# A change to a kernel

A Trainium2 kernel in Tile for eight cores. Each change is traced through the code before it is run; then its result is given, and at the end why.

## The reference

~~~python
import math
import jax, jax.numpy as jnp
from jax import lax
import numpy as np
D_MODEL = 1024
BATCH = 1
SEQ = 256
DEPTH = 2
MLA_HEADS = 8
MLA_NOPE = 64
MLA_ROPE = 32
MLA_QK = MLA_NOPE + MLA_ROPE
MLA_V = 64
Q_LORA = 384
KV_LORA = 256
ROPE_THETA = 10000.0
Q_BLOCK = 128
MLA_WIDTH = MLA_HEADS * MLA_V
HG_HEADS = 4
HG_DK = 128
HG_DV = 128
HG_CHUNK = 32
HG_KW = HG_HEADS * HG_DK
HG_WIDTH = HG_HEADS * HG_DV
D_FF = -(-8 * D_MODEL // (3 * 256)) * 256
NORM_EPS = 1e-6
IN_SPLITS = (Q_LORA, KV_LORA, MLA_ROPE, HG_KW, HG_KW, HG_WIDTH, HG_WIDTH, D_MODEL, D_MODEL)
D_IN = sum(IN_SPLITS)
kernel_name = "hybrid_mla_hgrn2_gated_merge"
def rms_norm(x, g):
    xf = x.astype(jnp.float32)
    y = xf * lax.rsqrt(jnp.mean(xf * xf, axis=-1, keepdims=True) + NORM_EPS)
    return (y * g.astype(jnp.float32)).astype(x.dtype)
def rope_tables(seq):
    pos = jnp.arange(seq, dtype=jnp.float32)
    inv_freq = 1.0 / (ROPE_THETA ** (jnp.arange(0, MLA_ROPE, 2, dtype=jnp.float32) / MLA_ROPE))
    ang = pos[:, None] * inv_freq[None, :]
    return jnp.cos(ang), jnp.sin(ang)
def apply_rope(x, cos, sin):
    half = x.shape[-1] // 2
    xf = x.astype(jnp.float32)
    x1, x2 = xf[..., :half], xf[..., half:]
    return jnp.concatenate([x1 * cos - x2 * sin, x1 * sin + x2 * cos], axis=-1).astype(x.dtype)
def mla_mixer(c_q, c_kv, k_pe, norm_cq, w_uq, norm_ckv, w_ukv, q_norm, k_norm, cos, sin):
    B, T, _ = c_q.shape
    q = (rms_norm(c_q, norm_cq) @ w_uq).reshape(B, T, MLA_HEADS, MLA_QK)
    kv = (rms_norm(c_kv, norm_ckv) @ w_ukv).reshape(B, T, MLA_HEADS, MLA_NOPE + MLA_V)
    k_nope, v = kv[..., :MLA_NOPE], kv[..., MLA_NOPE:]
    k = jnp.concatenate([k_nope, jnp.broadcast_to(k_pe[:, :, None, :], (B, T, MLA_HEADS, MLA_ROPE))], axis=-1)
    q = rms_norm(q, q_norm)
    k = rms_norm(k, k_norm)
    c, s = cos[:, None, :], sin[:, None, :]
    q = jnp.concatenate([q[..., :MLA_NOPE], apply_rope(q[..., MLA_NOPE:], c, s)], axis=-1)
    k = jnp.concatenate([k[..., :MLA_NOPE], apply_rope(k[..., MLA_NOPE:], c, s)], axis=-1)
    scale = MLA_QK ** -0.5
    outs = []
    for blk in range(T // Q_BLOCK):
        s0 = blk * Q_BLOCK
        s1 = s0 + Q_BLOCK
        qb, kb, vb = q[:, s0:s1], k[:, :s1], v[:, :s1]
        logits = jnp.einsum('bqhd,bkhd->bhqk', qb, kb).astype(jnp.float32) * scale
        mask = (s0 + jnp.arange(Q_BLOCK))[:, None] >= jnp.arange(s1)[None, :]
        logits = jnp.where(mask, logits, -jnp.inf)
        p = jax.nn.softmax(logits, axis=-1).astype(v.dtype)
        outs.append(jnp.einsum('bhqk,bkhd->bqhd', p, vb))
    return jnp.concatenate(outs, axis=1).reshape(B, T, MLA_WIDTH)
def hgrn2_mixer(q, f_logit, i, g, lb, out_norm):
    B, T, _ = q.shape
    N, C = T // HG_CHUNK, HG_CHUNK
    lbf = lb.astype(jnp.float32)
    log_f = jnp.logaddexp(jnp.log(lbf), jnp.log1p(-lbf) + jax.nn.log_sigmoid(f_logit.astype(jnp.float32)))
    k = -jnp.expm1(log_f)
    def to_chunks(a, d):
        return a.astype(jnp.float32).reshape(B, N, C, HG_HEADS, d).transpose(1, 0, 3, 2, 4)
    qc = to_chunks(q, HG_DK)
    kc = to_chunks(k, HG_DK)
    vc = to_chunks(i, HG_DV)
    bc = jnp.cumsum(to_chunks(log_f, HG_DK), axis=3)
    causal = jnp.arange(C)[:, None] >= jnp.arange(C)[None, :]
    def step(S, inp):
        qx, kx, vx, bx = inp
        b_last = bx[:, :, -1:, :]
        o_inter = jnp.einsum('bhck,bhkv->bhcv', qx * jnp.exp(bx), S)
        diff = bx[:, :, :, None, :] - bx[:, :, None, :, :]
        decay = jnp.exp(jnp.where(causal[:, :, None], diff, -jnp.inf))
        A = jnp.einsum('bhtk,bhsk,bhtsk->bhts', qx, kx, decay)
        o_intra = jnp.einsum('bhts,bhsv->bhtv', A, vx)
        S_new = jnp.exp(b_last[:, :, 0, :])[..., None] * S + jnp.einsum('bhsk,bhsv->bhkv', kx * jnp.exp(b_last - bx), vx)
        return S_new, o_inter + o_intra
    S0 = jnp.zeros((B, HG_HEADS, HG_DK, HG_DV), jnp.float32)
    _, o = lax.scan(step, S0, (qc, kc, vc, bc))
    o = o.transpose(1, 0, 3, 2, 4).reshape(B, T, HG_HEADS, HG_DV).astype(q.dtype)
    o = rms_norm(o, out_norm) * jax.nn.silu(g.reshape(B, T, HG_HEADS, HG_DV))
    return o.reshape(B, T, HG_WIDTH)
def setup_float32(seed: int = 0) -> dict:
    key = jax.random.key(0)
    ks = jax.random.split(key, 20)
    def w(k, shape, fan_in):
        return jax.random.normal(k, shape, jnp.float32) * fan_in ** -0.5
    def gain(k, shape):
        return 1.0 + 0.02 * jax.random.normal(k, shape, jnp.float32)
    L = DEPTH
    return {
        "x": jax.random.normal(ks[0], (BATCH, SEQ, D_MODEL), jnp.float32),
        "norm_mix": gain(ks[1], (L, D_MODEL)),
        "w_in": w(ks[2], (L, D_MODEL, D_IN), D_MODEL),
        "mla_norm_cq": gain(ks[3], (L, Q_LORA)),
        "mla_w_uq": w(ks[4], (L, Q_LORA, MLA_HEADS * MLA_QK), Q_LORA),
        "mla_norm_ckv": gain(ks[5], (L, KV_LORA)),
        "mla_w_ukv": w(ks[6], (L, KV_LORA, MLA_HEADS * (MLA_NOPE + MLA_V)), KV_LORA),
        "mla_q_norm": gain(ks[7], (L, MLA_QK)),
        "mla_k_norm": gain(ks[8], (L, MLA_QK)),
        "hg_lb_logits": 0.5 * jax.random.normal(ks[9], (L, HG_KW), jnp.float32),
        "hg_out_norm": gain(ks[10], (L, HG_DV)),
        "w_proj_a": w(ks[11], (L, MLA_WIDTH, D_MODEL), MLA_WIDTH),
        "w_proj_b": w(ks[12], (L, HG_WIDTH, D_MODEL), HG_WIDTH),
        "w_out": w(ks[13], (L, D_MODEL, D_MODEL), D_MODEL),
        "norm_ffn": gain(ks[14], (L, D_MODEL)),
        "w_gate": w(ks[15], (L, D_MODEL, D_FF), D_MODEL),
        "w_up": w(ks[16], (L, D_MODEL, D_FF), D_MODEL),
        "w_down": w(ks[17], (L, D_FF, D_MODEL), D_FF),
    }
def reference_float32(x, norm_mix, w_in, mla_norm_cq, mla_w_uq, mla_norm_ckv, mla_w_ukv, mla_q_norm, mla_k_norm,
              hg_lb_logits, hg_out_norm, w_proj_a, w_proj_b, w_out, norm_ffn, w_gate, w_up, w_down):
    T = x.shape[1]
    cos, sin = rope_tables(T)
    p = jax.nn.softmax(hg_lb_logits.astype(jnp.float32), axis=0)
    lower_bounds = jnp.maximum(jnp.cumsum(p, axis=0) - p[0:1], 0.0)
    offsets = [int(o) for o in np.cumsum(IN_SPLITS)[:-1]]
    for l in range(DEPTH):
        h = rms_norm(x, norm_mix[l])
        z = h @ w_in[l]
        c_q, c_kv, k_pe, hq, hf, hi, hg, g_a, g_b = jnp.split(z, offsets, axis=-1)
        y_a = mla_mixer(c_q, c_kv, k_pe, mla_norm_cq[l], mla_w_uq[l], mla_norm_ckv[l], mla_w_ukv[l],
                        mla_q_norm[l], mla_k_norm[l], cos, sin) @ w_proj_a[l]
        y_b = hgrn2_mixer(hq, hf, hi, hg, lower_bounds[l], hg_out_norm[l]) @ w_proj_b[l]
        y = jax.nn.sigmoid(g_a) * y_a + jax.nn.sigmoid(g_b) * y_b
        x = x + y @ w_out[l]
        h = rms_norm(x, norm_ffn[l])
        x = x + (jax.nn.silu(h @ w_gate[l]) * (h @ w_up[l])) @ w_down[l]
    return x
_drawn_inputs = setup_float32
def setup_float32(seed=0):
    import zlib
    import numpy as np
    out = dict(_drawn_inputs(seed))
    spreads = {}
    factors = {'mla_norm_cq': 8.0,
     'mla_norm_ckv': 8.0,
     'mla_q_norm': 8.0,
     'mla_k_norm': 8.0,
     'hg_out_norm': 5.457}
    for name, (base, spread) in spreads.items():
        noise = np.random.default_rng([zlib.crc32(name.encode()), seed]).standard_normal(out[name].shape)
        drawn = base * np.exp(spread * noise) if base else spread * noise
        out[name] = __import__('jax').numpy.asarray(drawn.astype(out[name].dtype))
    for name, factor in factors.items():
        out[name] = (out[name] * factor).astype(out[name].dtype)
    return out
def setup_inputs():
    return {k: jnp.asarray(v).astype(jnp.bfloat16) for k, v in setup_float32(0).items()}
def reference(**inputs):
    out = reference_float32(**{k: v.astype(jnp.float32) for k, v in inputs.items()})
    return jax.tree.map(lambda v: v.astype(jnp.bfloat16), out)
~~~

## The kernel

This version passes the check below. Parts that the changes do not touch are left out, as marked.

~~~python
import numpy as np
import ml_dtypes
import concourse.bass as bass
from concourse import mybir
FP32 = mybir.dt.float32
BF16 = mybir.dt.bfloat16
FP16 = mybir.dt.float16
AF = mybir.ActivationFunctionType
OP = mybir.AluOpType
AX = mybir.AxisListType
ALL8 = ("core_a", "core_b", "hbm")
GROUPS = [list(range(8))]
T = 256
EPS = 1e-6
O_CKV, O_KPE, O_HQ, O_HF, O_HI, O_HG, O_GA, O_GB = 384, 640, 672, 1184, 1696, 2208, 2720, 3744
FF_CHUNKS = [(0, 128), (128, 128), (256, 96)]
# ... lines 17 to 32 left out
def _tables():
    p = np.arange(128)
    ident = np.eye(128, dtype=np.float32)
    cneg = np.where(p[None, :] > p[:, None], -1e30, 0.0).astype(np.float32)
    hgm = np.zeros((128, 6, 64), np.float32)
    for l in range(6):
        h = 1 << l
        for c in range(64):
            b = c // h
            hgm[b * 2 * h:b * 2 * h + h, l, c] = 1.0
    pos = np.arange(T, dtype=np.float32)
    inv = (1.0 / (np.float32(10000.0) ** (np.arange(0, 32, 2, dtype=np.float32) / np.float32(32)))).astype(np.float32)
# ... lines 45 to 61 stand in the diff
    from contextlib import ExitStack
    with ExitStack() as es:
        sb = es.enter_context(tc.sbuf_pool(name="sb", bufs=1))
        ps = es.enter_context(tc.psum_pool(name="ps", bufs=1))
        _Kernel(tc, nc, ins, outs[0], sb, ps).run()
class _Plan:
# ... lines 68 to 73 stand in the diff
        i = len(self.tasks)
        deps = {}
        def dep(j, soft):
            deps[j] = deps.get(j, True) and soft
# ... lines 78 to 88 stand in the diff
            self.wr[k] = i
            self.rd[k] = []
        deps.pop(i, None)
        self.tasks.append([eng, dur, fn, list(deps), fill])
        return i
    def run(self):
        n = len(self.tasks)
        succ = [[] for _ in range(n)]
        for i, t in enumerate(self.tasks):
            for j in t[3]:
                succ[j].append(i)
        lp = [0.0] * n
        for i in range(n - 1, -1, -1):
            eng, dur = self.tasks[i][:2]
# ... lines 103 to 110 left out
        order = []
        while any(queue.values()):
            best = None
            for eng, q in queue.items():
# ... lines 115 to 117 left out
                t0 = min(max(ready[i], f) for i in q)
                c = [i for i in q if max(ready[i], f) <= t0]
                i = min(c, key=lambda j: j) if eng in ("W", "SP") else max(c, key=lambda j: (lp[j], -j))
                if best is None or (t0, i) < best[:2]:
                    best = (t0, i, eng)
            t0, i, eng = best
            queue[eng].remove(i)
            dur = self.tasks[i][1]
            free[eng] = t0 + dur
            order.append((t0, i))
            for j in succ[i]:
                ready[j] = max(ready[j], t0 + dur + self.lat(i, j))
                left[j] -= 1
                if not left[j]:
                    queue.setdefault(self.tasks[j][0], []).append(j)
# ... lines 133 to 160 stand in the diff
def _dv(n, k=1):
    return 69 + 1.04 * n + 57 * (k - 1)
def _av(n, sb=0):
    return 51 + 0.833 * n + 43 * sb
class _Kernel:
    def __init__(self, tc, nc, ins, out, sb, ps):
        self.tc, self.nc, self.ins, self.out, self.sb, self.psp = tc, nc, ins, out, sb, ps
        self.plan = _Plan()
        self.tiles = {}
        self.bank = [ps.tile([128, 512], FP32, name=f"bank{i}") for i in range(8)]
        self.W = [dict(), dict()]
        self.anchor = None
        self.anchors = {}
        self.plan_arrivals = []
    def T(self, name, shape, dt=FP32):
        if name not in self.tiles:
            self.tiles[name] = self.sb.tile(shape, dt, name=name)
        return self.tiles[name]
    def pe(self, dur, fn, r, w, fill=None):
        return self.plan.add("PE", dur, fn, r, w, fill)
    def filler(self, out):
        m, n = out.shape[0], out.shape[1]
        self.nc.tensor.matmul(out, lhsT=self.ones16[:, 0:m], rhs=self.ones16[:, 0:n], start=True, stop=True)
    def dv(self, dur, fn, r, w):
        return self.plan.add("DVE", dur, fn, r, w)
    def ac(self, dur, fn, r, w):
        return self.plan.add("ACT", dur, fn, r, w)
    def po(self, dur, fn, r, w):
        return self.plan.add("POOL", dur, fn, r, w)
    def tt(self, out, a, b, op=OP.mult):
        return self.nc.vector.tensor_tensor(out=out, in0=a, in1=b, op=op)
    def ts(self, out, a, s1, op0=OP.mult, s2=None, op1=None):
        if s2 is None:
            return self.nc.vector.tensor_scalar(out=out, in0=a, scalar1=s1, scalar2=None, op0=op0)
        return self.nc.vector.tensor_scalar(out=out, in0=a, scalar1=s1, scalar2=s2, op0=op0, op1=op1)
    def stt(self, out, a, s, b, op0=OP.mult, op1=OP.mult):
        return self.nc.vector.scalar_tensor_tensor(out=out, in0=a, scalar=s, in1=b, op0=op0, op1=op1)
    def act(self, out, in_, func, **kw):
        return self.nc.scalar.activation(out, in_, func, **kw)
    def mm(self, out, lhsT, rhs, start=True, stop=True, **kw):
        return self.nc.tensor.matmul(out, lhsT=lhsT, rhs=rhs, start=start, stop=stop, **kw)
    def rsqrt(self, out, in_):
        shp = list(in_.shape)
        n = int(np.prod(shp[1:]))
        mh = self.mh[:, 0:n]
        if len(shp) == 3:
            mh = mh.rearrange("p (a b) -> p a b", b=shp[2])
        self.nc.gpsimd.tensor_tensor(out=out, in0=in_, in1=mh, op=OP.pow)
    def exchange(self, nm, sends):
# ... lines 210 to 213 left out
        prev = self.plan_arrivals
        self.plan.add("POOL", 120, open_, prev, ["cc"])
        for k, (key, dst, src, pat, kind, rk, ns) in enumerate(sends):
# ... lines 217 to 222 left out
            self.plan.add("DMA", ns, lambda: None, [f"t:{nm}{k}"] + list(rk), [f"d:{nm}{k}"])
        def close():
            st["cm"].__exit__(None, None, None)
        self.plan.add("CLOSE", 0, close, [f"s:{nm}{k}" for k in range(len(sends))], ["cc", f"c:{nm}"])
        for k, s in enumerate(sends):
            self.plan.add("ARR", 0, lambda: None, [f"d:{nm}{k}"], [s[0]])
        self.plan_arrivals = [s[0] for s in sends]
    def wdma(self, ns, out, in_, key, eng=None):
        anchor = self.anchor
        def go():
            i = (eng or self.nc.sync).dma_start(out=out, in_=in_)
            if anchor is not None:
                self.tc.add_manual_dep(i.ins, self.anchors[anchor].ins.name,
                                       mybir.DependencyInfo(mybir.DependencyClass.Sync, mybir.DependencyReason.DATA),
# ... lines 237 to 243 stand in the diff
        return go
    def wz(self, l, name, cols, n):
        t = self.T(f"wz_{name}{l}", [128, 8, n], BF16)
        for i, (dst, c, w) in enumerate(cols):
            self.wdma(8 * max(w, 31) * 1.425, t[:, :, dst:dst + w],
                      self.ins["w_in"][l, :, bass.ds(c, w)].rearrange("(k p) n -> p k n", p=128), f"w:{name}{l}.{i}")
        self.W[l][name] = (t, [f"w:{name}{l}.{i}" for i in range(len(cols))])
    def lat_weights(self, l):
# ... lines 252 to 260 stand in the diff
        self.wz(l, "hq", [(0, self.h128 + O_HQ, 128)], 128)
    def v_weights(self, l):
        self.wz(l, "hi", [(0, self.oth + O_HI, 64), (64, self.c64 + O_HI, 64)], 128)
        self.wz(l, "hg", [(0, self.c64 + O_HG, 64)], 64)
    def gate_weights(self, l):
        self.wz(l, "ga", [(0, self.c128 + O_GA, 128)], 128)
        self.wz(l, "gb", [(0, self.c128 + O_GB, 128)], 128)
    def up_weights(self, l):
        nc, ins = self.nc, self.ins
        raw = self.T(f"wu{l}", [84, 8, 256], BF16)
        nc.gpsimd.memset(raw[:], 0.0)
        kv = ins["mla_w_ukv"][l].rearrange("(r p) n -> p r n", p=32)
        self.wdma(410, raw[0:48, :, 0:96], ins["mla_w_uq"][l].rearrange("(r p) n -> p r n", p=48), f"w:u{l}.0")
        self.wdma(182, raw[48:80, :, 96:160], kv[:, :, 0:64], f"w:u{l}.1")
        self.wdma(182, raw[48:80, :, 192:256], kv[:, :, 64:128], f"w:u{l}.2")
# ... lines 276 to 293 stand in the diff
                self.tt(gc[:, a], rt[:, :, 0:32], g)
                for hlf in range(2):
# ... lines 296 to 302 stand in the diff
        self.wdma(28, on[64:128, :], ins["hg_out_norm"][l].unsqueeze(1), f"w:on{l}")
        self.dv(69, lambda: self.ts(onf[64:128, :], on[64:128, :], -0.5), [f"w:on{l}"], [f"onf{l}"])
        nf, nff = self.T(f"nf{l}", [128, 1], BF16), self.T(f"nff{l}", [128, 1])
        self.wdma(56, nf[:], ins["norm_ffn"][l].unsqueeze(1), f"w:nf{l}")
        self.dv(69, lambda: nc.vector.tensor_copy(nff[:], nf[:]), [f"w:nf{l}"], [f"nff{l}"])
        W[l]["on"], W[l]["nf"] = onf, nff
        if l == 0:
            nm1, nm1f = self.T("nm1", [128, 1], BF16), self.T("nm1f", [128, 1])
            self.wdma(56, nm1[:], ins["norm_mix"][1, bass.ds(self.c128, 128)].unsqueeze(1), "w:nm1")
            self.dv(69, lambda: nc.vector.tensor_copy(nm1f[:], nm1[:]), ["w:nm1"], ["nm1f"])
            lbt, dl, th = self.T("lbt", [128, 2], BF16), self.T("dl", [128, 1]), self.T("lbth", [128, 1])
            hi, lo = self.T("lbhi", [128, 1]), self.T("lblo", [128, 1])
            self.wdma(112, lbt[:], ins["hg_lb_logits"][:, :].rearrange("l p -> p l"), "w:lbt")
            self.dv(69, lambda: self.tt(dl[:], lbt[:, 1:2], lbt[:, 0:1], OP.subtract), ["w:lbt"], ["dl"])
# ... lines 317 to 322 left out
    def proj_weights(self, l):
        ins = self.ins
        t = self.T(f"wab{l}", [128, 8, 128], BF16)
        self.wdma(728, t[64:128], ins["w_proj_b"][l].rearrange("(r p) n -> p r n", p=64), f"w:b{l}")
        self.wdma(728, t[0:64], ins["w_proj_a"][l].rearrange("(r p) n -> p r n", p=64), f"w:a{l}")
        self.W[l]["ab"] = t
        t = self.T(f"wo{l}", [128, 8, 128], BF16)
        self.wdma(1456, t[:], ins["w_out"][l].rearrange("(k p) n -> p k n", p=128), f"w:o{l}")
        self.W[l]["o"] = t
    def ffn_weights(self, l):
        ins = self.ins
        for nm, key in (("g", "w_gate"), ("up", "w_up")):
            t = self.T(f"w{nm}{l}", [128, 8, 352], BF16)
            self.wdma(2170, t[:], ins[key][l].rearrange("(k p) n -> p k n", p=128), f"w:{nm}{l}")
            self.W[l][nm] = t
        t = self.T(f"wd{l}", [128, 3, 1024], BF16)
        self.wdma(1590, t[:, 0:2, :], ins["w_down"][l, 0:256].rearrange("(k p) n -> p k n", p=128), f"w:d{l}.0")
        self.wdma(596, t[0:96, 2, :], ins["w_down"][l, 256:352], f"w:d{l}.1")
# ... lines 341 to 360 stand in the diff
        self.c48, self.c32, self.c4 = pid * 48, pid * 32, pid * 4
        self.c64, self.c128 = pid * 64, pid * 128
        self.h128 = (pid // 2) * 128
# ... lines 364 to 388 stand in the diff
        if l == 0:
            self.lat_weights(1)
    def load_in_ffn(self):
        self.anchor = "ffn0"
# ... lines 393 to 399 stand in the diff
        g = nc.gpsimd
        self.onesf = self.T("onesf", [8, 1])
        g.memset(self.onesf[:], 1.0)
        self.ones16 = self.T("ones16", [128, 256], FP16)
        g.memset(self.ones16[:], 1.0)
# ... lines 405 to 412 left out
        g.memset(self.g8[:], 96 * EPS)
    def norm_cols(self, src, rk, nm, bsrc=None):
        T_ = self.T
        m, rc, em = self.T("m" + nm, [128, 2]), self.T("rc" + nm, [128, 2]), self.T("em" + nm, [128, 2])
        if bsrc is not None:
            src = T_("ss" + nm, [128, 2])[:]
            self.dv(86, lambda: self.nc.vector.tensor_reduce(out=src, in_=bsrc[:].rearrange("p r c -> p c r"), op=OP.add, axis=AX.X),
                    rk, ["ss" + nm])
            rk = ["ss" + nm]
# ... lines 422 to 428 stand in the diff
    def norm_rows(self, rc, nm):
        r, r16 = self.T("r" + nm, [128, 256]), self.T("r16", [128, 2], FP16)
        pr = self.bank[7][:, 0:256]
        def bc():
            for j in range(2):
                self.mm(pr[:, j * 128:(j + 1) * 128], r16[:, j:j + 1].to_broadcast([128, 128]), self.ident16)
        self.pe(130, bc, ["r16", "w:ch"], ["b7"])
        self.ac(264, lambda: self.act(r[:], pr, AF.Copy), ["b7"], ["r" + nm])
        return r, pr
    def start(self):
        nc = self.nc
        ssq, junk = self.T("ssq0", [128, 2]), self.T("junk", [128, 2, 1024], BF16)
        for _ in range(8):
            self.filler(self.bank[7][:, 256:512])
        xg, xlo = self.T("xg0", [128, 8, 256], FP16), self.T("xlo", [128, 8, 256], FP16)
        self.xlo = xlo
        slots = [(1, 0), (2, 0), (3, 0), (4, 0), (5, 0), (6, 0)]
        for k in range(8):
            b, c = slots[k % 6]
            pt = self.bank[b][:].bitcast(BF16)[:, 2 * c:2 * c + 256]
            key = f"b{b}"
# ... lines 450 to 461 left out
    def mixer(self, l, xg, nm):
        nc, W = self.nc, self.W[l]
        V, g = nc.vector, nc.gpsimd
        T, tt, ts, stt, act, mm = self.T, self.tt, self.ts, self.stt, self.act, self.mm
        pe, dv, ac, po_ = self.pe, self.dv, self.ac, self.po
        B = self.bank
        hi = slice(64, 128)
        H = [slice(0, 128), slice(128, 256)]
        hp = l == 0
# ... lines 471 to 489 left out
        else:
            for h in range(2):
                pe(530, lambda h=h: zmm(zz[h], wl, xg, H[h]), wk("lat") + (X0, X1)[h], [zk[h]], zz[h])
        lat = T(f"lat{l}", [84, nl, 256], FP16)
        lsq = T("lsq", [84, 256], BF16)
        lst = T("lst", [128, 2, 2])
        gl = T(f"gr{l}", [84, 1])
        sm = B[7][:, 496:512]
        for h in range(2):
            if hp:
                ac(250, lambda h=h: act(lat[:, 0, H[h]], zz[h], AF.Copy, scale=gl[:]), [zk[h], f"gr{l}"], [f"lat.{h}"])
            else:
                dv(_dv(128, 2), lambda h=h: ts(lat[:, 0, H[h]], zz[h], gl[:]), [zk[h], f"gr{l}"], [f"lat.{h}"])
            if hp:
# ... lines 504 to 510 stand in the diff
        LST = T(f"LST{l}", [128, 8, 4])
        ns = 956 if hp else 478
        self.exchange(f"L{l}", [
            ("LAT.0", LAT[:, :, :, H[0]], lat[:, :, H[0]], "R p a f -> S p R a f", "repeat", ["lat.0"], ns),
            ("LAT.1", LAT[:, :, :, H[1]], lat[:, :, H[1]], "R p a f -> S p R a f", "repeat", ["lat.1"], ns),
            ("LST", LST[:], lst[:].rearrange("p j c -> p (j c)"), "R p f -> S p R f", "repeat", ["lst.0", "lst.1"], 46)])
        self.load_after_lat(l)
        if hp:
            rcol, mcol, emcol = self.norm_cols(T("ssq0", [128, 2])[:], ["ssq0.0", "ssq0.1"], nm)
        else:
            rcol, mcol, emcol = self.norm_cols(None, ["ST" + nm], nm, T("ST" + nm, [128, 8, 2]))
        r, rp = self.norm_rows(rcol, nm)
        rk = "r" + nm
        z1, z2, z3, zi = B[2][:, 0:256], B[3][:, 0:256], B[5][:, 0:256], B[4][:, 0:256]
        pe(900, lambda: zmm(z1, W["hf"][0], xg), XA + wk("hf"), ["b2"], z1)
        hfr, th = T("hfr", [128, 256]), T("thf", [128, 256])
# ... lines 527 to 551 left out
        po = B[3][:, 0:256]
# ... lines 553 to 641 left out
        UJ = [B[6][:, 0:256], B[0][:, 0:256]]
        ub = ["b6", "b0"]
        wu = W["u"][0]
        for j in range(2):
            def up(j=j):
# ... lines 647 to 662 left out
        for j in range(2):
            ac(_av(192), lambda j=j: act(SQ[:, j], UJ[j][:, 0:192], AF.Square), [ub[j]], [f"SQ.{j}"])
            dv(269, lambda j=j: V.tensor_reduce(out=g6[:, j].rearrange("p a b -> p (a b)"),
                                                in_=SQ[:, j].rearrange("p (g e) -> p g e", e=32), op=OP.add, axis=AX.X),
               [f"SQ.{j}"], [f"g6.{j}"])
        g8, ms = self.g8, T("ms", [128, 2, 2])
        dv(82, lambda: tt(g8[:, :, :, 0:3], g6[:], w6[:].rearrange("p j (a b) -> p j a b", b=3)), ["g6.0", "g6.1", "w6"], ["g8"])
        dv(86, lambda: V.tensor_reduce(out=ms[:], in_=g8[:], op=OP.add, axis=AX.X), ["g8"], ["ms"])
        rq, rkk, qs, ks = T("rq", [128, 2]), T("rk", [128, 2]), T("qs", [128, 2]), T("ks", [128, 2, 2])
        po_(664, lambda: self.rsqrt(rkk[:], ms[:, :, 1]), ["ms"], ["rk"])
        po_(664, lambda: self.rsqrt(rq[:], ms[:, :, 0]), ["ms"], ["rq"])
        dv(71, lambda: stt(qs[:], rq[:], SQ96, rc[:, :, 0]), ["rq", "rc"], ["qs"])
        def kscale():
            tt(ks[:, :, 0], rkk[:], rc[:, :, 1])
# ... lines 677 to 684 stand in the diff
        for j in range(2):
            ac(_av(64), lambda j=j: act(QK[:, 0, j, 0:64], UJ[j][:, 0:64], AF.Copy), [ub[j]], [f"Qn.{j}"])
        for j in range(2):
            X = UJ[j][:, 0:192].rearrange("p (a c) -> p a c", a=2)[:, :, 64:96]
            dv(135, lambda j=j, X=X: tt(RT[:, 0, j], X, gc[:, :, j]), [ub[j], f"gcs{l}.0", f"gcs{l}.1"], [f"RT0.{j}"])
            for hf in range(2):
                o = 1 - hf
                dv(102, lambda j=j, X=X, hf=hf, o=o: tt(RT[:, 1, j, :, hf * 16:hf * 16 + 16], X[:, :, o * 16:16 + o * 16],
                                                        gs[:, :, j, hf * 16:hf * 16 + 16]),
                   [ub[j], f"gcs{l}.0", f"gcs{l}.1"], [f"RT1.{j}.{hf}"])
            dv(135, lambda j=j: tt(QK[:, :, j, 64:96], RT[:, 0, j], RT[:, 1, j], OP.add),
               [f"RT0.{j}", f"RT1.{j}.0", f"RT1.{j}.1"], [f"Qp.{j}"])
            dv(135, lambda j=j: ts(QK[:, 1, j, 0:64], UJ[j][:, 96:160], ks[:, j, 0:1]), [ub[j], "ks"], [f"Kn.{j}"])
        dv(135, lambda: tt(QK[:, 1, :, 64:96], QK[:, 1, :, 64:96], ks[:, :, 1:2].to_broadcast([128, 2, 32])), ["Qp.0", "Qp.1", "ks"], ["Kp"])
        sg = {}
# ... lines 700 to 710 left out
        pt = [(B[b][0:96, 0:256] if hp else B[b][:].bitcast(FP16)[0:96, 0:256]).rearrange("p (j t) -> p j t", j=2) for b in (5, 4)]
# ... lines 712 to 733 left out
        tb = ["b5", "b4"]
# ... lines 735 to 790 left out
    def resid(self, delta, dk, gain, gk, nm):
        T = self.T
        H = [slice(0, 128), slice(128, 256)]
# ... lines 794 to 796 left out
        for h in range(2):
# ... lines 798 to 801 left out
            self.dv(160, lambda h=h: self.ts(xo[:, H[h]], xn[:, H[h]], gain[:]), [f"xn{nm}.{h}", gk], [f"xgo.{h}"])
            self.ac(200, lambda h=h: self.act(sq[:, H[h]], xn[:, H[h]], AF.Square), [f"xn{nm}.{h}"], [f"xsq.{h}"])
        if gain is None:
# ... lines 805 to 807 left out
        p1, st = self.bank[7][:, 0:2], T("st", [128, 2])
        for h in range(2):
            self.pe(40, lambda h=h: self.mm(p1[:, h:h + 1], sq[:, H[h]], self.onesb[:]), [f"xsq.{h}"], ["b7"])
        self.dv(70, lambda: self.nc.vector.tensor_copy(st[:], p1), ["b7"], ["st"])
        XG, ST = T("XG" + nm[0], [128, 8, 256], FP16), T("ST" + nm, [128, 8, 2])
        self.exchange("X" + nm, [
            (f"XG{nm}.{h}", XG[:, :, H[h]], xo[:, H[h]], "R p f -> S p R f", "repeat", [f"xgo.{h}"], 728) for h in range(2)] + [
# ... lines 815 to 878 stand in the diff
        for h in range(2):
            def total(h=h):
                for R in range(8):
                    mm(pr[h], self.ident16, RV[:, h, R, :], R == 0, R == 7)
            self.pe(530, total, [f"RV.{h}"], [f"b{2 + h}"], pr[h])
        return self.resid(pr, ["b2", "b3"], T("nm1f", [128, 1]) if l == 0 else None, "nm1f", f"f{l}")
    def finish(self, xb):
        nc, T = self.nc, self.T
        FO, fo = T("FO", [128, 2, 8, 128], BF16), T("fo", [128, 2, 128], BF16)
        pt = [self.bank[b][:].bitcast(BF16)[:, 0:128] for b in (4, 5)]
        for j in range(2):
            self.pe(70, lambda j=j: nc.tensor.transpose(pt[j], xb[:, j * 128:(j + 1) * 128], self.identb), [f"xnf1.{j}"], [f"b{4 + j}"])
            self.dv(130, lambda j=j: nc.vector.tensor_copy(fo[:, j, :], pt[j]), [f"b{4 + j}"], [f"fo.{j}"])
# ... lines 892 to 897 left out
    def own_x(self):
        px = self.bank[5][:].bitcast(BF16)[:, 0:256]
        xres = self.T("xres0", [128, 256])
        def tr():
            for j in range(2):
                self.nc.tensor.transpose(px[:, j * 128:(j + 1) * 128], self.xown[:, j, :], self.identb)
# ... lines 904 to 906 left out
    def run(self):
        self.consts()
        self.load()
        xg, nm = self.start(), "x0"
        for l in range(2):
            xg = self.mixer(l, xg, nm)
            xg = self.ffn(l, xg, f"a{l}")
            nm = f"f{l}"
        self.finish(xg)
        self.plan.filler = self.filler
# ... lines 917 to 919 left out
~~~

## The check

Each version is built for the chip and then run in the instruction-level simulator with its race detector on. The run must end, and the outputs must be finite and agree with the reference within bounds. A version can fail by a data race, a semaphore race, a deadlock, NaN or inf, wrong values, a read of memory that it has not written, or a refusal by the build. The simulator fills memory that was never written with NaN and refuses most reads of bytes that still belong to an earlier tile. Tile gives a tile its slot at its first write; tiles of one tag take their slots in the order in which the code first writes them, while other ready work may be reordered; a deadlock over slots is found when the kernel is built. The race detector takes semaphore waits and drains, with what follows from them, as order. Queue order serves between TensorE's matmuls and transposes, except in the row-tile case below; on another engine it does not order a compute instruction's write after an earlier compute instruction's read, whatever the distance. It also counts as data races, when nothing orders them, two engines on one PSUM bank and 32-partition quadrant, reads included; two matmuls from different row tiles of one tiling mode into one bank and quadrant; and two Pool instructions in which different Q7 cores both read or both write the same 16 partitions, the cores being counted from each operand's start partition. A wait on an engine's compute instruction covers its earlier compute instructions. Most reads of SBUF or PSUM bytes last written under another tensor's name are refused, padding included.

## Change 1, to the kernel above

~~~diff
--- before.py
+++ after.py
@@ -45,17 +45,18 @@
     ang = pos[:, None] * inv[None, :]
     cs = np.concatenate([np.cos(ang), np.cos(ang), -np.sin(ang), np.sin(ang)], axis=1).astype(np.float32)
     rope = np.ascontiguousarray(cs.reshape(2, 128, 64).transpose(1, 0, 2))
-    h16 = np.concatenate([ident, hgm.reshape(128, 384)], axis=1).astype(np.float16)
-    b16 = np.concatenate([ident, cneg], axis=1).astype(ml_dtypes.bfloat16)
     sel = np.zeros((128, 2), np.float32)
     sel[0:48, 0] = 1.0
     sel[48:80, 1] = 1.0
-    b16 = np.concatenate([b16, sel.astype(ml_dtypes.bfloat16)], axis=1)
     kpe = np.zeros((4, 8, 32), np.float32)
     for r in range(8):
         for i in range(4):
             kpe[i, r, r * 4 + i] = 1.0
-    return h16, b16, rope, ident, kpe.astype(ml_dtypes.bfloat16)
+    bf = ml_dtypes.bfloat16
+    parts = [rope.reshape(128, 128), ident, ident.astype(np.float16), hgm.reshape(128, 384).astype(np.float16),
+             cneg.astype(bf), sel.astype(bf)]
+    blob = np.concatenate([np.ascontiguousarray(p).view(np.float32) for p in parts], axis=1)
+    return ident.astype(bf), blob, kpe.astype(bf)
 SQ96 = 96.0 ** 0.5
 def kernel(tc, ins, outs):
     nc = tc.nc
@@ -68,6 +69,7 @@
     LAT = {"PE": 200, "DVE": 130, "ACT": 145, "POOL": 120, "SEND": 400, "DMA": 340, "W": 900, "SP": 600}
     def __init__(self):
         self.tasks = []
+        self.war = []
         self.wr = {}
         self.rd = {}
     def add(self, eng, dur, fn, r=(), w=(), fill=None):
@@ -78,11 +80,15 @@
         for k in r:
             if k in self.wr:
                 dep(self.wr[k], False)
+        war = []
         for k in w:
             if k in self.wr:
                 dep(self.wr[k], False)
+                war.append(self.wr[k])
             for j in self.rd.get(k, ()):
                 dep(j, False)
+                war.append(j)
+        self.war.append(war)
         for k in r:
             self.rd.setdefault(k, []).append(i)
         for k in w:
@@ -133,28 +139,23 @@
         assert len(order) == n
         self.order = order
         pes = [(t0, i) for t0, i in order if self.tasks[i][0] == "PE"]
-        extra = {}
-        end = 1500.0
+        pos = {i: k for k, (_, i) in enumerate(order)}
+        after = {}
+        end, prev = 1500.0, None
         for t0, i in pes:
-            fill = self.tasks[i][4]
-            if fill is not None and t0 - end > 700:
-                extra[i] = int((t0 - end - 500) * 0.65 / 110)
-            end = t0 + self.tasks[i][1]
-        after = {}
-        prev = None
-        for t0, i in pes:
-            if i in extra:
-                after.setdefault(prev, []).append(i)
-            prev = i
+            dur, fill = self.tasks[i][1], self.tasks[i][4]
+            if fill is not None and prev is not None and t0 - end > 600:
+                if all(pos[j] < pos[prev] for j in self.war[i]):
+                    after.setdefault(prev, []).append((fill, int((t0 - end - 400) * 0.7 / 110)))
+            if dur >= 100 or prev is None:
+                end, prev = t0 + dur, i
+            if fill is not None:
+                end = t0 + dur
         for _, i in order:
-            if self.tasks[i][0] == "PE" and i == pes[0][1]:
-                self.fill_all(after.get(None, ()), extra)
             self.tasks[i][2]()
-            self.fill_all(after.get(i, ()), extra)
-    def fill_all(self, which, extra):
-        for i in which:
-            for _ in range(extra[i]):
-                self.filler(self.tasks[i][4])
+            for fill, n in after.get(i, ()):
+                for _ in range(n):
+                    self.filler(fill)
     def lat(self, i, j):
         a, b = self.tasks[i][0], self.tasks[j][0]
         return 0 if a == b == "PE" else self.LAT.get(a, 0)
@@ -237,7 +238,7 @@
                                        reason="weights after")
         if anchor is not None and ("sp:" + anchor) not in self.plan.wr:
             self.plan.add("SP", 0, lambda: None, ["an:" + anchor], ["sp:" + anchor])
-        self.plan.add("W", ns, go, ["sp:" + anchor] if anchor is not None else [], [key])
+        self.plan.add("W", max(ns, 420), go, ["sp:" + anchor] if anchor is not None else [], [key])
     def mark(self, name, task_fn):
         def go():
             self.anchors[name] = task_fn()
@@ -252,9 +253,10 @@
         nc, ins = self.nc, self.ins
         self.wz(l, "lat", [(0, self.c48, 48), (48, self.c32 + O_CKV, 32), (80, self.c4 + O_KPE, 4)], 84)
         gb, gr = self.T(f"grb{l}", [84, 1], BF16), self.T(f"gr{l}", [84, 1])
-        nc.gpsimd.memset(gb[:], 1.0)
-        self.wdma(20, gb[0:48, :], ins["mla_norm_cq"][l].unsqueeze(1), f"w:grb{l}.0")
-        self.wdma(14, gb[48:80, :], ins["mla_norm_ckv"][l].unsqueeze(1), f"w:grb{l}.1")
+        if l:
+            nc.gpsimd.memset(gb[:], 1.0)
+            self.wdma(20, gb[0:48, :], ins["mla_norm_cq"][l].unsqueeze(1), f"w:grb{l}.0")
+            self.wdma(14, gb[48:80, :], ins["mla_norm_ckv"][l].unsqueeze(1), f"w:grb{l}.1")
         self.dv(69, lambda: nc.vector.tensor_copy(gr[:], gb[:]), [f"w:grb{l}.0", f"w:grb{l}.1"], [f"gr{l}"])
     def q_weights(self, l):
         self.wz(l, "hf", [(0, self.h128 + O_HF, 128)], 128)
@@ -276,18 +278,20 @@
         self.wdma(14, raw[80:84, :, 160:192], self.kpe_t[:, :, :], f"w:u{l}.3")
         self.W[l]["u"] = (raw, [f"w:u{l}.{i}" for i in range(4)])
         qn = self.T(f"qn{l}", [128, 2, 96], BF16)
-        self.wdma(137, qn[:, 0, :], ins["mla_q_norm"][l:l + 1, :].to_broadcast([128, 96]), f"w:qn{l}.0")
-        self.wdma(137, qn[:, 1, :], ins["mla_k_norm"][l:l + 1, :].to_broadcast([128, 96]), f"w:qn{l}.1")
+        if l:
+            self.wdma(137, qn[:, 0, :], ins["mla_q_norm"][l:l + 1, :].to_broadcast([128, 96]), f"w:qn{l}.0")
+            self.wdma(137, qn[:, 1, :], ins["mla_k_norm"][l:l + 1, :].to_broadcast([128, 96]), f"w:qn{l}.1")
         V = nc.vector
-        qf, gk, gc2 = self.T(f"qf{l}", [128, 2, 96]), self.T(f"gk{l}", [96, 1]), self.T(f"gkc{l}", [64, 2], BF16)
+        qf, gk, gkr = self.T(f"qf{l}", [128, 2, 96]), self.T(f"gk{l}", [96, 1]), self.T(f"gkr{l}", [1, 64])
         self.W[l]["gk"] = gk
         nc.gpsimd.memset(gk[:], 1.0)
-        self.wdma(20, gc2[:, 0:1], ins["mla_q_norm"][l, 0:64].unsqueeze(1), f"w:gkc{l}.0")
-        self.wdma(20, gc2[:, 1:2], ins["mla_k_norm"][l, 0:64].unsqueeze(1), f"w:gkc{l}.1")
-        self.dv(70, lambda: self.tt(gk[0:64, :], gc2[:, 0:1], gc2[:, 1:2]), [f"w:gkc{l}.0", f"w:gkc{l}.1"], [f"gk{l}"])
         gc, gs = self.T(f"gc{l}", [128, 2, 2, 32]), self.T(f"gs{l}", [128, 2, 2, 32])
         rt = self.rope
         self.dv(169, lambda: V.tensor_copy(qf[:], qn[:]), [f"w:qn{l}.0", f"w:qn{l}.1"], [f"qf{l}"])
+        gp = self.bank[7][0:64, 500:501]
+        self.dv(70, lambda: self.tt(gkr[:], qf[0:1, 0, 0:64], qf[0:1, 1, 0:64]), [f"qf{l}"], [f"gkr{l}"])
+        self.pe(40, lambda: self.mm(gp, gkr[:], self.onesf[0:1, :]), [f"gkr{l}"], ["b7"])
+        self.dv(70, lambda: V.tensor_copy(gk[0:64, :], gp), ["b7"], [f"gk{l}"])
         for a in range(2):
             def gains(a=a):
                 g = qf[:, a, 64:96].unsqueeze(1).to_broadcast([128, 2, 32])
@@ -296,7 +300,7 @@
                     o = 1 - hlf
                     g2 = qf[:, a, 64 + o * 16:80 + o * 16].unsqueeze(1).to_broadcast([128, 2, 16])
                     self.tt(gs[:, a, :, hlf * 16:hlf * 16 + 16], rt[:, :, 32 + hlf * 16:48 + hlf * 16], g2)
-            self.dv(340, gains, [f"qf{l}", "w:rope"], [f"gcs{l}.{a}"])
+            self.dv(340, gains, [f"qf{l}", "w:ch"], [f"gcs{l}.{a}"])
     def small(self, l):
         nc, ins, W = self.nc, self.ins, self.W
         on, onf = self.T(f"on{l}", [128, 1], BF16), self.T(f"onf{l}", [128, 1])
@@ -341,20 +345,26 @@
         self.W[l]["d"] = t
     def load(self):
         nc, ins = self.nc, self.ins
-        h16, b16, rope, ident, kpe = _tables()
+        ident, blob, kpe = _tables()
         x = ins["x"]
+        act_q = nc.scalar
         self.xt = self.T("xt", [128, 2, 1024], BF16)
         nm8 = self.T("nm8", [8, 128], BF16)
-        self.cb = self.T("cb", [128, 258], BF16)
-        self.wdma(200, self.cb[:], nc.inline_tensor(b16, name="tb16")[:, :], "w:cb")
-        self.wdma(800, self.xt[:, 0, :], x[0, 0:128, :], "w:x0")
-        self.wdma(20, nm8[:], ins["norm_mix"][0].rearrange("(k p) -> k p", p=128), "w:nm8", nc.scalar)
-        self.wdma(800, self.xt[:, 1, :], x[0, 128:256, :], "w:x1")
+        self.wdma(20, nm8[:], ins["norm_mix"][0].rearrange("(k p) -> k p", p=128), "w:nm8", act_q)
+        gb = self.T("grb0", [84, 1], BF16)
+        nc.gpsimd.memset(gb[:], 1.0)
+        self.wdma(20, gb[0:48, :], ins["mla_norm_cq"][0].unsqueeze(1), "w:grb0.0", act_q)
+        self.wdma(14, gb[48:80, :], ins["mla_norm_ckv"][0].unsqueeze(1), "w:grb0.1", act_q)
+        qn = self.T("qn0", [128, 2, 96], BF16)
+        self.wdma(137, qn[:, 0, :], ins["mla_q_norm"][0:1, :].to_broadcast([128, 96]), "w:qn0.0", act_q)
+        self.wdma(137, qn[:, 1, :], ins["mla_k_norm"][0:1, :].to_broadcast([128, 96]), "w:qn0.1", act_q)
+        self.cb = self.T("cb", [128, 128], BF16)
+        self.wdma(100, self.cb[:], nc.inline_tensor(ident, name="tident")[:, :], "w:cb")
+        for j in range(2):
+            self.wdma(800, self.xt[:, j, :], x[0, j * 128:(j + 1) * 128, :], f"w:x{j}")
         pn = self.bank[7][:].bitcast(BF16)[:, 0:8]
         self.nmf = self.T("nmf", [128, 8])
         self.identb = self.cb[:, 0:128]
-        self.cneg = self.cb[:, 128:256]
-        self.sel = self.cb[:, 256:258]
         self.pe(100, lambda: nc.tensor.transpose(pn, nm8[:], self.cb[0:8, 0:8]), ["w:nm8", "w:cb"], ["b7"], self.bank[7][:, 256:512])
         self.dv(73, lambda: nc.vector.tensor_copy(self.nmf[:], pn), ["b7"], ["nmf"])
         pid = nc.sync.partition_id()
@@ -364,25 +374,24 @@
         self.oth = self.h128 + self.h128 + 64 - self.c64
         self.lat_weights(0)
         self.q_weights(0)
-        self.ch = self.T("ch", [128, 512], FP16)
-        self.wdma(364, self.ch[:], nc.inline_tensor(h16, name="th16")[:, :], "w:ch")
-        self.rope = self.T("rope", [128, 2, 64])
-        self.wdma(199, self.rope[:], nc.inline_tensor(rope, name="trope")[:, :, :], "w:rope")
+        bt = self.T("blob", [128, 577])
+        self.wdma(820, bt[:], nc.inline_tensor(blob, name="tblob")[:, :], "w:ch")
+        self.rope = bt[:, 0:128].rearrange("p (j c) -> p j c", j=2)
+        self.idf = bt[:, 128:256]
+        self.ident16 = bt[:].bitcast(FP16)[:, 512:640]
+        self.hgm = bt[:].bitcast(FP16)[:, 640:1024].rearrange("p (l c) -> p l c", l=6)
+        self.cneg = bt[:].bitcast(BF16)[:, 1024:1152]
+        self.sel = bt[:].bitcast(BF16)[:, 1152:1154]
         self.kpe_t = nc.inline_tensor(kpe, name="tkpe")
         self.up_weights(0)
-        self.ident16 = self.ch[:, 0:128]
-        self.hgm = self.ch[:, 128:512].rearrange("p (l c) -> p l c", l=6)
-        self.idf = self.T("idf", [128, 128])
-        self.ident_np = ident
     def load_after_lat(self, l):
         ins = self.ins
         self.anchor = f"lst{l}"
         if l == 0:
             self.v_weights(0)
-            self.wdma(199, self.idf[:], self.nc.inline_tensor(self.ident_np, name="tidf")[:, :], "w:idf")
             self.xown = self.T("xown", [128, 2, 128], BF16)
             self.wdma(364, self.xown[:], ins["x"][0, :, bass.ds(self.c128, 128)].rearrange("(j p) d -> p j d", p=128), "w:xown")
-            self.gate_weights(l)
+        self.gate_weights(l)
         self.small(l)
         self.proj_weights(l)
         self.ffn_weights(l)
@@ -393,7 +402,6 @@
         self.q_weights(1)
         self.v_weights(1)
         self.up_weights(1)
-        self.gate_weights(1)
     def consts(self):
         nc = self.nc
         nc.scalar.preload_act_table_set("exp_and_others")
@@ -422,7 +430,7 @@
         self.dv(70, lambda: self.ts(m[:], src, 1.0 / 1024, OP.mult, EPS, OP.add), rk, ["m" + nm])
         r16 = self.T("r16", [128, 2], FP16)
         self.po(664, lambda: self.rsqrt(r16[:], m[:]), ["m" + nm], ["r16"])
-        if nm[0] != "a":
+        if True:
             self.po(664, lambda: self.rsqrt(rc[:], m[:]), ["m" + nm], ["rc" + nm])
         self.dv(70, lambda: self.ts(em[:], m[:], EPS), ["m" + nm], ["em" + nm])
         return rc, m, em
@@ -504,7 +512,7 @@
                 dv(_dv(128, 2), lambda h=h: stt(lat[:, 1, H[h]], zz[h], gl[:], lat[:, 0, H[h]], OP.mult, OP.subtract),
                    [zk[h], f"lat.{h}"], [f"lat.{h}"])
             ac(_av(128), lambda h=h: act(lsq[:, H[h]], zz[h], AF.Square), [zk[h]], [f"lsq.{h}"])
-            pe(30, lambda h=h: mm(sm[:, 2 * h:2 * h + 2], lsq[:, H[h]], self.sel[0:84, :]), [f"lsq.{h}"], ["b7"])
+            pe(30, lambda h=h: mm(sm[:, 2 * h:2 * h + 2], lsq[:, H[h]], self.sel[0:84, :]), [f"lsq.{h}", "w:ch"], ["b7"])
             go = lambda h=h: tt(lst[:, h], sm[:, 2 * h:2 * h + 2], self.cmean[:])
             dv(73, self.mark(f"lst{l}", go) if h else go, ["b7"], [f"lst.{h}"] + ([f"an:lst{l}"] if h else []))
         LAT = T(f"LAT{l}", [84, 8, nl, 256], FP16)
@@ -677,8 +685,8 @@
             tt(ks[:, :, 1], rkk[:], rcol[:])
         dv(142, kscale, ["rk", "rc", "rc" + nm], ["ks"])
         qdt = FP32 if hp else FP16
-        qid = self.idf[:] if hp else self.ident16
-        idk = "w:idf" if hp else "w:ch"
+        qid = self.idf if hp else self.ident16
+        idk = "w:ch"
         QK = T(f"QK{l}", [128, 2, 2, 96], qdt)
         RT = T("RT", [128, 2, 2, 2, 32])
         gc, gs = T(f"gc{l}", [128, 2, 2, 32]), T(f"gs{l}", [128, 2, 2, 32])
@@ -815,64 +823,60 @@
             ("ST" + nm, ST[:], st[:], "R p f -> S p R f", "repeat", ["st"], 23)])
         return XG
     def ffn(self, l, xg, nm):
-        nc, W, T, tt, mm = self.nc, self.W[l], self.T, self.tt, self.mm
-        V, g, B = nc.vector, nc.gpsimd, self.bank
+        nc, W, T, mm = self.nc, self.W[l], self.T, self.mm
+        V, B = nc.vector, self.bank
         H = [slice(0, 128), slice(128, 256)]
-        XK = [f"XG{nm}.0", f"XG{nm}.1"]
-        cols = self.norm_cols(None, ["ST" + nm], nm, T("ST" + nm, [128, 8, 2]))
-        r, rp = self.norm_rows(cols[0], nm)
-        rk = "r" + nm
-        slot = {("g", 0): 0, ("g", 1): 6, ("g", 2): 1, ("up", 0): 2, ("up", 1): 3, ("up", 2): 5}
-        hd, sg = T("hd", [128, 3, 256], FP16), T("sgate", [128, 3, 256])
-        def chunk(p, w, c0, n, c):
-            for k in range(8):
-                i = mm(p[0:n, c], w[:, k, c0:c0 + n], xg[:, k, c], k == 0, k == 7)
-            return i
-        def put(nmw, m, halves):
-            c0, n = FF_CHUNKS[m]
-            b = slot[nmw, m]
-            p, keys = B[b][:, 0:256], [f"b{b}"]
-            if halves:
-                for h in range(2):
-                    fn = lambda h=h: chunk(p, W[nmw], c0, n, H[h])
-                    if (nmw, m, h, l) == ("g", 0, 0, 0):
-                        fn = self.mark("ffn0", fn)
-                        self.pe(530, fn, [XK[h], f"w:{nmw}{l}"], keys + ["an:ffn0"], p)
-                    else:
-                        self.pe(530, fn, [XK[h], f"w:{nmw}{l}"], keys, p if (m, h) == (0, 0) else None)
-            else:
-                self.pe(900, lambda: chunk(p, W[nmw], c0, n, slice(0, 256)), XK + [f"w:{nmw}{l}"], keys)
-            return p, keys, n
-        for m in range(3):
-            p, keys, n = put("g", m, m < 2)
-            gr, th = T(f"gr_{m % 2}", [128, 256]), T(f"gth_{m % 2}", [128, 256])
-            rr, rkm = (r[:], rk)
-            self.dv(335, lambda p=p, n=n, gr=gr, rr=rr: tt(gr[0:n], p[0:n, :], rr[0:n]), keys + [rkm], [f"fgr{m % 2}"])
-            self.ac(307, lambda n=n, gr=gr, th=th: self.act(th[0:n], gr[0:n], AF.Tanh, scale=0.5), [f"fgr{m % 2}"], [f"fth{m % 2}"])
-            self.dv(335, lambda n=n, gr=gr, th=th: self.stt(th[0:n], th[0:n], 1.0, gr[0:n], OP.add, OP.mult), [f"fgr{m % 2}"], [f"fth{m % 2}"])
-            self.po(620, lambda n=n, m=m, th=th: g.tensor_tensor(out=sg[0:n, m, :], in0=th[0:n], in1=r[0:n], op=OP.mult),
-                    [f"fth{m % 2}", rk], [f"fsg{m}"])
+        ST, ss = T("ST" + nm, [128, 8, 2]), T("ss" + nm, [128, 2])
+        m, m4, r2, rh = T("fm", [128, 2]), T("fm4", [128, 2]), T("fr2", [128, 2]), T("frh", [128, 2])
+        self.dv(86, lambda: V.tensor_reduce(out=ss[:], in_=ST[:].rearrange("p r c -> p c r"), op=OP.add, axis=AX.X),
+                ["ST" + nm], ["ss" + nm])
+        self.dv(70, lambda: self.ts(m4[:], ss[:], 4.0 / 1024, OP.mult, 4 * EPS, OP.add), ["ss" + nm], ["fm4"])
+        self.po(664, lambda: self.rsqrt(rh[:], m4[:]), ["fm4"], ["frh"])
+        self.dv(70, lambda: self.ts(m[:], ss[:], 1.0 / 1024, OP.mult, EPS, OP.add), ["ss" + nm], ["fm"])
+        self.dv(80, lambda: V.reciprocal(r2[:], m[:]), ["fm"], ["fr2"])
+        gb, ub, tb = ["b0", "b1"], ["b6", "b2"], ["b5", "b3"]
+        bank = {f"b{i}": B[i] for i in range(8)}
+        hdt = T("hdT", [128, 3, 256], FP16)
+        for h in range(2):
+            pg, pu = bank[gb[h]][:, 0:352], bank[ub[h]][:, 0:352]
+            pt = bank[tb[h]][:].bitcast(FP16)[:, 0:384].rearrange("p (m t) -> p m t", m=3)
+            th, hd = T(f"fth{h}", [128, 352]), T(f"fhd{h}", [128, 352], FP16)
+            def proj(p, w, h=h):
+                for k in range(8):
+                    i = mm(p, xg[:, k, H[h]], w[:, k, :], k == 0, k == 7)
+                return i
+            fn = lambda pg=pg, proj=proj: proj(pg, W["g"])
+            first = (l, h) == (0, 0)
+            self.pe(1180, self.mark("ffn0", fn) if first else fn, [f"XG{nm}.{h}", f"w:g{l}"],
+                    [gb[h]] + (["an:ffn0"] if first else []), pg[:, 0:256])
+            self.pe(1180, lambda pu=pu, proj=proj: proj(pu, W["up"]), [f"XG{nm}.{h}", f"w:up{l}"], [ub[h]])
+            self.ac(_av(352) + 93, lambda h=h, pg=pg, th=th: self.act(th[:], pg, AF.Tanh, scale=rh[:, h:h + 1]), [gb[h], "frh"], [f"fth.{h}"])
+            self.dv(_dv(352), lambda pg=pg, th=th: self.stt(th[:], th[:], 1.0, pg, OP.add, OP.mult), [gb[h]], [f"fth.{h}"])
+            self.dv(_dv(352, 2), lambda h=h, pu=pu, th=th, hd=hd: self.stt(hd[:], th[:], r2[:, h:h + 1], pu), [ub[h], f"fth.{h}", "fr2"], [f"fhd.{h}"])
+            def tr(hd=hd, pt=pt):
+                for m_, (c0, n) in enumerate(FF_CHUNKS):
+                    nc.tensor.transpose(pt[0:n, m_, :], hd[:, c0:c0 + n], self.ident16)
+            self.pe(180, tr, [f"fhd.{h}", "w:ch"], [tb[h]])
+            self.ac(264, lambda h=h, pt=pt: self.act(hdt[:, 0:2, H[h]], pt[:, 0:2, :], AF.Copy), [tb[h]], [f"hdT.{h}a"])
+            self.dv(150, lambda h=h, pt=pt: V.tensor_copy(hdt[0:96, 2, H[h]], pt[0:96, 2, :]), [tb[h]], [f"hdT.{h}b"])
         if l == 0:
             self.load_in_ffn()
-        for m in range(3):
-            p, keys, n = put("up", m, False)
-            self.dv(335, lambda p=p, n=n, m=m: tt(hd[0:n, m, :], p[0:n, :], sg[0:n, m, :]), keys + [f"fsg{m}"], [f"hd{m}"])
         PF, RV = T("PF", [128, 2, 8, 128], FP16), T("RV", [128, 2, 8, 128], FP16)
-        banks = {(0, 0): (4, ["b4"]), (0, 1): (0, ["b0"]), (1, 0): (6, ["b6"]), (1, 1): (1, ["b1"])}
+        banks = {(0, 0): 4, (0, 1): 0, (1, 0): 6, (1, 1): 1}
         for h in range(2):
             for q in range(2):
-                b, keys = banks[h, q]
+                b = banks[h, q]
                 pf = B[b][:].rearrange("p (s t) -> p s t", s=4)
                 def down(h=h, q=q, pf=pf):
                     for s in range(4):
                         S = q * 4 + s
-                        for m, (c0, n) in enumerate(FF_CHUNKS):
-                            mm(pf[:, s, :], W["d"][0:n, m, S * 128:(S + 1) * 128], hd[0:n, m, H[h]], m == 0, m == 2)
-                self.pe(720, down, ["hd0", "hd1", "hd2", f"w:d{l}.0", f"w:d{l}.1"], keys)
+                        for m_, (c0, n) in enumerate(FF_CHUNKS):
+                            mm(pf[:, s, :], W["d"][0:n, m_, S * 128:(S + 1) * 128], hdt[0:n, m_, H[h]], m_ == 0, m_ == 2)
+                self.pe(800, down, [f"hdT.{h}a", f"hdT.{h}b", f"w:d{l}.0", f"w:d{l}.1"], [f"b{b}"])
                 if q:
-                    self.ac(478, lambda h=h, pf=pf: self.act(PF[:, h, 4:8], pf, AF.Copy), keys, [f"PF.{h}1"])
+                    self.ac(478, lambda h=h, pf=pf: self.act(PF[:, h, 4:8], pf, AF.Copy), [f"b{b}"], [f"PF.{h}1"])
                 else:
-                    self.dv(598, lambda h=h, pf=pf: V.tensor_copy(PF[:, h, 0:4], pf), keys, [f"PF.{h}0"])
+                    self.dv(598, lambda h=h, pf=pf: V.tensor_copy(PF[:, h, 0:4], pf), [f"b{b}"], [f"PF.{h}0"])
         self.exchange(f"R{l}", [
             (f"RV.{h}", RV[:, h], PF[:, h], "R p S f -> S p R f", "rearrange", [f"PF.{h}0", f"PF.{h}1"], 728) for h in range(2)])
         pr = [B[2][:, 0:128], B[3][:, 0:128]]
~~~

### Trace

1. Hunks in order.
- `_tables`: fp32 `blob` replaces `h16`, `b16` and `rope`; a bf16 ident is returned alone.
- `_Plan`: a `war` list per task; fillers are placed after an earlier long PE task; `fill_all` is removed.
- `wdma`: modelled duration becomes at least 420.
- `lat_weights`, `up_weights`: the l=0 loads of `grb0` and `qn0` move into `load`; `gkc` is replaced by `gkr`, with a PE matmul into `bank[7][0:64, 500:501]`; key "w:rope" becomes "w:ch".
- `load`: ACT-queue loads, `cb` [128,128], `blob` [128,577].
- `load_after_lat`, `load_in_ffn`: `gate_weights(1)` moves.
- `norm_cols`: `if True`.
- `mixer`: "w:ch" on the `sel` matmul; `qid`, `idk`.
- `ffn`: rewritten token-major on banks 0, 1, 6, 2, 5, 3, then 4, 0, 6, 1 for the down projection.

2. Do the blob offsets match the views? In fp32 columns: rope 128, ident 128, fp16 ident 64, hgm 384/2=192, cneg 64, sel 1. The sum is 577, as in the tile. In halfwords, fp16 ident starts at 256*2=512 and ends at 640; hgm ends at 640+384=1024; cneg ends at 1152; sel ends at 1154. The slices `512:640`, `640:1024`, `1024:1152`, `1152:1154` agree.
Could a packed pair be an fp32 NaN? 1.0 in fp16 is 0x3C00, 1.0 in bf16 is 0x3F80, and -1e30 in bf16 has exponent bits below all ones, so every word is finite. The copy is fp32 to fp32 and casts nothing.

3. Is any blob view read before its DMA is emitted? `norm_rows` lists "w:ch"; `gains` lists "w:ch"; the `sel` matmul now lists it; `idk = "w:ch"` covers `idf`. The users of `cneg` and `hgm` are in left-out lines. Printed lines show that `lst` feeds exchange L0, and that `lst` comes from the `sel` matmul behind "w:ch"; the up projection and scores of attention lie behind that exchange. The masking line is not visible, so only this indirect order can be claimed.

4. `grb0` and `qn0`: is a tile loaded under one name and read under another? `load` makes `T("grb0", [84, 1], BF16)`, and `lat_weights(0)` asks for `grb{l}`, the same cached tile. The memset to 1.0 is issued directly while `load` runs; DMAs 0:48 and 48:80 follow in plan order, leaving rows 80:84 at 1.0. Keys "w:grb0.0/1" and "w:qn0.0/1" are written by the moved `wdma` calls before the `gr` and `qf` tasks are added, so those reads find their writers.

5. The new `gk` path. `gkr` [1,64] fp32 is written by a DVE product of `qf[0:1, 0, 0:64]` and `qf[0:1, 1, 0:64]`. The matmul has lhsT [1,64], rhs `onesf[0:1, :]` [1,1], output [64,1]: shapes agree, both operands are fp32 starting at partition 0, and `onesf` is memset in `consts`, which `run` calls before `load`.
Does column 500 meet live data? `sm` uses columns 496 to 499 and `norm_rows` uses 0 to 255. The skill page on PSUM says a `first_mm` write clears bits of the whole bank over its quadrants but not the data; printed bank-7 groups are single matmuls, so no partial sum is lost. Both PE and DVE tasks carry "b7", and Tile serializes two engines on a bank of one tensor. The old `gk` was the same product, and rows 64 to 96 keep the memset 1.0.

6. For l=1, `up_weights(1)` runs inside `ffn(0)`. Can its "b7" task close a cycle? The gp matmul needs `qf1`, whose DMA waits on anchor "ffn0", set by the h=0 gate projection. That projection needs `XGa0.0`, not b7 from this task. The later `p1` task of `resid` waits for gp, which is delay only. Emission follows one topological order, and tiles have separate names, so no slot is waited for.

7. Fillers. Can one destroy data still to be read? For task i, `war` holds the last writer and all readers of each written key. The test `all(pos[j] < pos[prev] for j in self.war[i])` demands all of them emitted before `prev`, and the filler is emitted after `prev`. Later users of the key depend on i. Example: gate h=0, fill `pg[:, 0:256]` on bank 0; the mixer's readers of "b0" are in `war[i]`; if one is emitted after `prev`, no filler is placed. If all precede, Tile orders the filler behind them, and i restarts at k==0. With `prev` None the first task gets none. Keys in left-out lines for shared banks cannot be inspected.

8. FFN arithmetic. `mm(p, xg[:, k, H[h]], w[:, k, :])` gives [128 tokens, 352], 352 fp32 being 1408 bytes, within a bank. `ss` is [token, half], as `p1[:, h:h+1]` makes it, so `rh[:, h:h+1]` and `r2[:, h:h+1]` are per-partition scalars of the right tokens. `rh` = (4(mean+eps))^-0.5 = half of r. The tanh argument is r*g/2, as before. Then (tanh+1)*g*r²*u. The old form was (tanh+1)*(g r)*r*u: the same value, factor 2 included, whatever later lines do with it.

9. Closures: `m` is used late by the `reciprocal` lambda. Is it rebound? The loops use `m_`, so `m` stays the `fm` tile. `pg`, `pu`, `pt`, `th`, `hd` and `proj` are bound as defaults. `proj` returns its last matmul, so `mark("ffn0")` receives an instruction.

10. Operands: the first `stt` reads `th` from SBUF and `pg` from PSUM; the second reads `th` and `pu`. Each has one PSUM input, as the skill page on PSUM requires. Transposes are fp16 into an fp16 view, 128 columns each at even starts, so the page's pairing of 2-byte slots keeps every element in place. m_=0,1 fill 128 rows and m_=2 fills 96; the copies read `pt[:, 0:2, :]` and `pt[0:96, 2, :]`, all written. The down projection reads `hdt[0:n, m_, H[h]]`, with n=96 for the last.

11. ACT and DVE both read bank `tb[h]`, which a plan key alone would not order. The page counts even two reads as a collision. Tile's bank tracker serializes different engines within one bank tensor, so this is ordered.

12. Bank reuse for h=0, 1 and down: b0 is read by tanh and the first stt, and down (0,1) depends on "b0"; b6 is read by the second stt before (1,0); b1 before (1,1); `total` on b2, b3 follows the readers of `pu` and `pt`. l=1 reuses the tiles under the same keys.

13. `gate_weights(1)` now runs in `load_after_lat(1)`, the place where l=0 already loads its gates, with anchor "lst1" marked just before. Space falls: constants 2564 to 2308 bytes, FFN temporaries about 7 KiB to about 4 KiB.

14. Weighing: no fault is established. The riskiest new access is the filler placed far ahead of its owner, closed by the `pos[j] < pos[prev]` test; next is the unseen `cneg` read, gated through `sel` and exchange L0. The forecast is a pass.

Verdict before the run: it passes the check (chance of passing: 82 in 100).

### Result

The version passed the check.

## Why change 1 passed

A near version produced NaN or inf:

~~~text
concourse.bass_interp.WorkerFailure: Worker process crashed during simulation: 1 (exit code 1), 2 (exit code 1), 3 (exit code 1), 4 (exit code 1), 5 (exit code 1), 6 (exit code 1), 7 (exit code 1), 8 (exit code 1)
Worker 1 raised bass_rust.NonfiniteError: tblob has 172 nan elements, 0.1164428076256499%
(The other workers' errors are in this exception's `raised`, and on stderr.)
~~~

From that version to this one:

~~~diff
--- before.py
+++ after.py
@@ -56,5 +56,5 @@
     parts = [rope.reshape(128, 128), ident, ident.astype(np.float16), hgm.reshape(128, 384).astype(np.float16),
              cneg.astype(bf), sel.astype(bf)]
-    blob = np.concatenate([np.ascontiguousarray(p).view(np.uint16) for p in parts], axis=1).view(bf)
+    blob = np.concatenate([np.ascontiguousarray(p).view(np.float32) for p in parts], axis=1)
     return ident.astype(bf), blob, kpe.astype(bf)
 SQ96 = 96.0 ** 0.5
@@ -375,12 +375,12 @@
         self.lat_weights(0)
         self.q_weights(0)
-        bl = self.T("blob", [128, 1154], BF16)
-        self.wdma(820, bl[:], nc.inline_tensor(blob, name="tblob")[:, :], "w:ch")
-        self.rope = bl[:, 0:256].bitcast(FP32).rearrange("p (j c) -> p j c", j=2)
-        self.idf = bl[:, 256:512].bitcast(FP32)
-        self.ident16 = bl[:, 512:640].bitcast(FP16)
-        self.hgm = bl[:, 640:1024].bitcast(FP16).rearrange("p (l c) -> p l c", l=6)
-        self.cneg = bl[:, 1024:1152]
-        self.sel = bl[:, 1152:1154]
+        bt = self.T("blob", [128, 577])
+        self.wdma(820, bt[:], nc.inline_tensor(blob, name="tblob")[:, :], "w:ch")
+        self.rope = bt[:, 0:128].rearrange("p (j c) -> p j c", j=2)
+        self.idf = bt[:, 128:256]
+        self.ident16 = bt[:].bitcast(FP16)[:, 512:640]
+        self.hgm = bt[:].bitcast(FP16)[:, 640:1024].rearrange("p (l c) -> p l c", l=6)
+        self.cneg = bt[:].bitcast(BF16)[:, 1024:1152]
+        self.sel = bt[:].bitcast(BF16)[:, 1152:1154]
         self.kpe_t = nc.inline_tensor(kpe, name="tkpe")
         self.up_weights(0)
~~~

The easiest place to break is the packing of fp32, fp16 and bf16 tables into one array, because the message shows that the simulator tests `tblob` for non-finite elements. For an array that is loaded in its declared dtype, as here, what counts as NaN depends on the dtype the array is declared with.

The line that keeps it right is `np.ascontiguousarray(p).view(np.float32)`. As fp32 words, `rope` and `ident` keep their own finite values. A packed pair takes its exponent from its upper half: 1.0 is 0x3C00 in fp16 and 0x3F80 in bf16, and -1e30 in bf16 has an exponent below all ones. No word can be NaN. The tile `[128, 577]` is fp32 too, so the load casts nothing, and the bitcast views restore each dtype.

The near version ended its packing with `.view(bf)`. Every fp32 word then became two bf16 elements, and the lower one is raw mantissa bits, which can have an all-ones exponent. `ident` has zero lower halves, the upper halves of `rope` keep its finite exponents, and the 16-bit tables hold only patterns that are finite as bf16 (0x3C00 included), so the 172 elements lie in the lower halves of `rope`. 172 of 128 × 1154 = 147712 is the message's 0.11644%. The rule comes from the message and the code. The views address the same bytes in both versions, so this is a fault of the declared dtype; what the near version would compute on a chip is not run.

The trace in hindsight. The forecast was right. Step 2 decided it: it asked whether a packed pair could be an fp32 NaN and answered from the exponents.

Step 13 is false twice. "constants 2564 to 2308 bytes": after the change `blob` is 2308 and `cb` is 256, again 2564. "FFN temporaries about 7 KiB to about 4 KiB": the removed `gr_`, `gth_`, `hd` and `sgate` are 2048 + 2048 + 1536 + 3072 = 8704 bytes, and the new `hdT`, `fth`, `fhd` are 1536 + 2816 + 1408 = 5760. Space still falls.

Steps 3 and 7 rested on left-out lines, the `cneg` and `hgm` readers and the keys of shared banks; the pass settles both for this version in the simulator.

To carry over. When tables of several dtypes are packed into one inline tensor and loaded in its declared dtype, check that every element is finite in the dtype the whole tensor is declared with: the lower half of an fp32 word, read as bf16, may be NaN.
